# A change to a kernel

A Trainium2 kernel in raw Bass. Each change is traced through the code before it is run; then its result is given, and at the end why.

## The inputs

From the reference program:

~~~python
D_MODEL = 2048
BATCH = 1
SEQ = 256
DEPTH = 1
Q_BLOCK = 128
ROPE_THETA = 10000.0
NORM_EPS = 1e-6
MLA_HEADS = 8
MLA_NOPE_DIM = 128
MLA_ROPE_DIM = 64
MLA_V_DIM = 128
MLA_Q_LORA = 512
MLA_KV_LORA = 256
MLA_OUT = MLA_HEADS * MLA_V_DIM
DIFF_HEADS = 4
DIFF_HEAD_DIM = 128
DIFF_V_DIM = 2 * DIFF_HEAD_DIM
DIFF_W = DIFF_HEADS * 2 * DIFF_HEAD_DIM
DIFF_OUT = DIFF_HEADS * DIFF_V_DIM
MIX_WIDTH = MLA_OUT + DIFF_OUT
IN_SPLITS = (MLA_Q_LORA, MLA_KV_LORA, MLA_ROPE_DIM, DIFF_W, DIFF_W, DIFF_W)
IN_WIDTH = sum(IN_SPLITS)
MEM_TOKENS = 256
X_HEADS = 4
X_HEAD_DIM = 128
X_WIDTH = X_HEADS * X_HEAD_DIM
FFN_HIDDEN = int(math.ceil(8 * D_MODEL / 3 / 256) * 256)
PLE_DIM = 256
HEAD_DIM = 128
ATTN_HEADS = 8
RET_HEADS = 8
ATTN_WIDTH = ATTN_HEADS * HEAD_DIM
RET_WIDTH = RET_HEADS * HEAD_DIM
MIX_WIDTH_2 = ATTN_WIDTH + RET_WIDTH
IN_COLS = 3 * ATTN_WIDTH + 4 * RET_WIDTH
D_FF = -(-(8 * D_MODEL) // (3 * 256)) * 256
MOBA_BLOCK = 256
MOBA_TOPK = 3
MOBA_Q_CHUNK = 32
def setup_inputs(seed=0):
    out = dict(first_inputs(seed))
    for name, value in second_inputs(seed + 1).items():
        if name != "x":
            out[name + "_2"] = value
    return out
def setup_inputs(seed=0):
    import zlib
    import numpy as np
    out = dict(_drawn_inputs(seed))
    spreads = {}
    factors = {'g_q_lat': 8.0,
     'g_kv_lat': 8.0,
     'g_diff_sub': 3.783,
     'g_xattn': 8.0,
     'g_mem': 8.0,
     'g_ffn': 3.384,
     'q_norm_2': 8.0,
     'k_norm_2': 8.0,
     'g_ret_2': 2.997,
     'g_ple_2': 22.25,
     'b_ple_gate_2': 200.0}
    for name, (base, spread) in spreads.items():
        noise = np.random.default_rng([zlib.crc32(name.encode()), seed]).standard_normal(out[name].shape)
        drawn = base * np.exp(spread * noise) if base else spread * noise
        out[name] = __import__('jax').numpy.asarray(drawn.astype(out[name].dtype))
    for name, factor in factors.items():
        out[name] = (out[name] * factor).astype(out[name].dtype)
    return out
~~~

## The kernel

This version passes the check below. Parts that the changes do not touch are left out, as marked.

~~~python
from contextlib import ExitStack, contextmanager
import numpy as np
import concourse.bass as bass
from concourse import mybir
F32 = mybir.dt.float32
F32R = mybir.dt.float32r
I32 = mybir.dt.int32
ALU = mybir.AluOpType
ACT = mybir.ActivationFunctionType
AX = mybir.AxisListType
P = 128
T = 256
TT = T // P
D = 2048
KC = D // P
CB = 4
NB = CB * P
UK = 2
UE = UK * NB
RING = 4
MLA_H, NOPE, ROPE, Q_LAT, KV_LAT = 8, 128, 64, 512, 256
DIFF_H = 4
X_H = 4
A_H = R_H = 8
HID = 5632
PLE = 256
GROUPS = (4, 4, 3)
assert sum(GROUPS) * NB == HID and max(GROUPS) * CB <= KC
LAMBDA_INIT = 0.8 - 0.6 * 1.0
EPS = 1e-6
EPS_DIFF = 1e-5
NEG = -1e30
BCOLS = CB * T
VECTORS = (("g_mix", KC), ("g_q_lat", Q_LAT // P), ("g_kv_lat", KV_LAT // P), ("g_xattn", KC), ("g_mem", KC),
# ... lines 35 to 37 left out
VCOL = {}
for _name, _n in VECTORS:
    VCOL[_name] = sum(n for m, n in VECTORS[:len(VCOL)])
VN = sum(n for _, n in VECTORS)
VCOL["g_both"] = VN
THETA = 10000.0
ROUNDER = 1.5 * 2.0 ** 23
TWO_PI_1 = 6.28125
TWO_PI_2 = round((2 * np.pi - TWO_PI_1) * 2 ** 20) / 2 ** 20
TWO_PI_PARTS = (TWO_PI_1, TWO_PI_2, float(2 * np.pi - TWO_PI_1 - TWO_PI_2))
PI_IN = 3.1415925
C_IDENT, C_MASK, C_FREQ, C_N = 0, P, 2 * P, 2 * P + 4
U_IN = (Q_LAT + 512 + 3 * 1024) // NB * (KC // UK)
U_UQ = 3 * (Q_LAT // P // UK)
U_UKV = 4 * (KV_LAT // P // UK)
U_X = KC // UK
U_RES = D // NB * (KC // UK)
U_XO = D // NB * (CB // UK)
U_MLP = 2 * sum(GROUPS) * (KC // UK) + sum(D // NB * g * CB // UK for g in GROUPS)
U_IN2 = 14 * (KC // UK)
U_PLE = D // NB * (PLE // P // UK)
UNITS = U_IN + U_UQ + U_UKV + 2 * U_X + U_RES + U_X + U_XO + U_MLP + U_IN2 + U_RES + U_MLP + U_PLE + U_RES
AT_MEM = U_IN + U_UQ + U_UKV + RING
AT_DECAY = AT_MEM - RING + 2 * U_X + U_RES + U_X + U_XO + U_MLP + U_IN2 + RING
AT_P = AT_DECAY
N_MEM, N_DECAY, N_P = D * T // P // UE, R_H // 2, 1
RAWS = UNITS + N_MEM + N_DECAY + N_P
class Tally:
    def __init__(self):
        self.fixed, self.per, self.turn = 0, 0, None
    def add(self, n=1):
        self.fixed += n
        return self.value()
    def value(self, back=0):
        if self.turn is None:
            return self.fixed - back
        return self.turn * self.per + (self.fixed - back)
@contextmanager
def turns(engine, n, counts):
    start = {tally: tally.fixed for tally in counts}
    with engine.Fori(0, n) as turn:
        for tally, per in counts.items():
            tally.turn, tally.per = turn, per
        yield turn
    for tally, per in counts.items():
        assert tally.fixed - start[tally] == per, (tally.fixed - start[tally], per)
        tally.fixed += (n - 1) * per
        tally.turn = None
FIRST_JOBS = [("diff", h) for h in range(DIFF_H)] + [("mla", h) for h in range(MLA_H)]
CROSS_JOBS = [("cross", h) for h in range(X_H)]
SECOND_JOBS = [("ret", h) for h in range(R_H)] + [("moba", h) for h in range(A_H)]
JOBS = FIRST_JOBS + CROSS_JOBS + SECOND_JOBS
SCALE = {"mla": (NOPE + ROPE) ** -0.5, "diff": P ** -0.5, "cross": P ** -0.5, "moba": P ** -0.5}
def slot_of(n):
    return (n + (n < len(FIRST_JOBS))) % 2
def nth(n, kinds):
    return sum(kind in kinds for kind, _ in JOBS[:n + 1])
SOFT = ("diff", "mla", "cross", "moba")
KEPT = ("diff", "ret")
SPLIT = ("mla", "cross", "moba")
def outputs_at(n0, n_jobs, step):
    return [n for n in range(n0, n0 + n_jobs) if n - n0 + (1 if JOBS[n][0] == "ret" else 3) == step]
def two_blocks(nc: bass.Bass, stream, x_in, vectors, consts, tables, positions, out):
    with ExitStack() as ctx:
        def sb(name, shape, dt=F32):
            return ctx.enter_context(nc.sbuf_tensor(name, shape, dt))
        def sem(name):
            return ctx.enter_context(nc.semaphore(name))
# ... lines 106 to 113 left out
        heads = sb("heads", [P, 14 * BCOLS])
# ... lines 115 to 129 left out
        acc = ctx.enter_context(nc.psum_tensor("acc", [P, 2, BCOLS], F32))
        pt = ctx.enter_context(nc.psum_tensor("pt", [P, 2, 2 * T], F32))
        po = ctx.enter_context(nc.psum_tensor("po", [P, 2, 2 * T], F32))
# ... lines 133 to 150 left out
        hi_ready = sem("hi_ready")
# ... lines 152 to 163 left out
        head_done = sem("head_done")
        kept_ready = sem("kept_ready")
        head_split = sem("head_split")
# ... lines 167 to 170 left out
        def chunks(t, first, n=CB):
            return t[:, first * T:(first + n) * T]
        def block_of(t, b):
            return t[:, bass.ds(b * BCOLS, BCOLS)]
        def by_chunk(ap):
            return ap.rearrange("p (c t) -> p c t", c=CB)
        def over_chunks(row):
            return row.rearrange("p (o t) -> p o t", o=1).broadcast_to([P, CB, T])
        def gain(name, c):
            return vec[:, bass.ds(c + VCOL[name], 1)]
# ... lines 181 to 186 left out
        DQ, DK, DV, QN, QR, KN, MV, KR = 0, 8, 16, 24, 32, 36, 44, 52
        XK, XV, XQ = 0, 4, 8
        AQ, AK, AV, RQ, RK, RV, RG = 0, 8, 16, 24, 32, 40, 48
        PP = 0
        NU = KC // UK
        NBD = D // NB
        ROTATED_FIRST, ROTATED_SECOND = 6, 8 + 2
# ... lines 194 to 196 left out
            def load(r, slot):
                sp.dma_start(raw[:, slot, :], stream[bass.ds(r, 1)].rearrange("o p n -> (o p) n"))\
                    .then_inc(raw_landed[slot], 16)
            def load_x(b):
                sp.dma_start(block_of(x, b), block_of(x_in, b)).then_inc(x_landed[b], 16)
# ... lines 202 to 219 left out
        def _(pool):
            pool.dma_start(con[:, :], consts).then_inc(con_landed, 16)
            pool.dma_start(tmp_b[:, 0:T].bitcast(I32), positions.rearrange("(o t) -> o t", o=1).broadcast_to([P, T]))\
                .then_inc(con_landed, 16)
            pool.wait_ge(heads_ready, ROTATED_FIRST)
            pool.dma_start(tab[:, :], tables).then_inc(tab_landed, 16)
        @block.tensor
        def _(pe):
# ... lines 228 to 230 left out
            def unit_split():
                u = units.fixed - 1
                extra = (u >= AT_MEM) * N_MEM + (u >= AT_DECAY) * N_DECAY + (u >= AT_P) * N_P
                return units.value() + extra
# ... lines 235 to 271 left out
            def released(n):
                if n >= 0:
                    kind = JOBS[n][0]
                    if kind in KEPT:
                        pe.wait_ge(kept_ready, nth(n, KEPT))
                    else:
                        pe.wait_ge(head_split, nth(n, SPLIT))
            def means_read():
                if means.fixed:
                    pe.wait_ge(ms_ready, means.fixed)
# ... lines 282 to 297 left out
            def added_sums(both=False, src=tmp_c, n=NBD):
                return lambda: token_sums(src, 1, (sums_ready, seen.add(n + 1)), both=both)
            def tile_sums(n, both=False):
                return lambda: token_sums(tmp_c, n, (tile_squares, tiles.add()), both=both)
            def transposed_read():
                means_read()
                if job[0]:
                    pe.wait_ge(probsT_ready, nth(transposed[0], SOFT))
            def head_sums(src, per=1):
                pe.wait_ge(tile_squares, tiles.add())
                transposed_read()
                for h in range(4):
                    for t in range(TT):
                        for c in range(per):
                            at = (h * per + c) * T + t * P
                            last = pe.matmul(pt[:, 0, h * TT + t:h * TT + t + 1], src[:, at:at + P], ones[:, 0:1],
                                             start=h == 0 and t == 0 and c == 0, stop=c == per - 1,
                                             skip_group_check=True)
                last.then_inc(sums_done, 1)
                means.add()
            def spread():
                pe.wait_ge(inverse_ready, spreads.add())
                transposed_read()
                for h in range(4):
                    for t in range(TT):
                        at = h % 2 * T + t * P
                        last = pe.matmul(pt[:, h // 2, at:at + P],
                                         r_head[:, h * TT + t:h * TT + t + 1].broadcast_to([P, P]), ident,
                                         start=h % 2 == 0 and t == 0, stop=True, skip_group_check=True)
                last.then_inc(sums_done, 1)
                means.add()
            transposed = [-1]
            def operand_need(base):
                return lambda ki: (operand_ready, base + ki * UK // CB + 1)
            def residual(n_units, act, need=None, mid=None, peel=False):
                if mid or peel:
                    one_block(n_units, act, need=need, mid=mid)
                    one_block(n_units, act)
                with turns(pe, NBD // 2 - bool(mid or peel), {units: 2 * n_units, blocks: 2}):
                    for _ in range(2):
                        one_block(n_units, act, need=None if mid or peel else need)
# ... lines 339 to 352 left out
            def scores(n):
# ... lines 354 to 368 left out
                for comp in range(2 if kind == "diff" else 1):
                    parts = {"diff": [(DQ + 2 * h + comp, DK + 2 * h + comp)],
                             "mla": [(QN + h, KN + h), (QR + h // 2, KR + h % 2)],
                             "cross": [(XQ + h, XK + h)], "moba": [(AQ + h, AK + h)]}[kind]
# ... lines 373 to 416 left out
            def first_scores():
                assert slot_of(job[0]) == blocks.fixed % 2
                pe.wait_ge(block_taken, blocks.fixed - 1)
                pe.wait_ge(heads_ready, rotated.fixed)
                scores(job[0])
            def attend(n_jobs, at=None, after=None, started=False):
                n0 = job[0]
                pe.wait_ge(block_taken, blocks.fixed)
                for i in range(n_jobs + 3):
                    if started <= i < n_jobs:
                        scores(n0 + i)
                    if at and i in at:
                        at[i]()
                    if 2 <= i < n_jobs + 2:
                        transposes(n0 + i - 2)
                    for n in outputs_at(n0, n_jobs, i):
                        values(n)
                    if after and i in after:
                        after[i]()
# ... lines 436 to 452 left out
            def memory_keys(part, mid=None):
                if part[0] == 0:
                    pe.wait_ge(exp_ready, len(FIRST_JOBS))
                one_block(NU, norm, need=lambda ki: (raw_read, AT_MEM + ki * UK // CB + 1), mid=mid, part=part)
# ... lines 457 to 473 left out
            def both_sums():
                token_sums(tmp_c, 1, (sums_ready, seen.add(2 * NBD + 2)), both=True)
                token_sums(tmp_b, 1, bank=1, both=True)
# ... lines 477 to 489 left out
            def embedding():
                pe.wait_ge(exp_ready, nth(len(JOBS), SOFT))
                one_block(1, norm, need=lambda ki: (raw_read, AT_P + N_MEM + N_DECAY + N_P))
# ... lines 493 to 507 left out
        def _(act):
            raws, units, taken, rows, means, nmaxs = (Tally() for _ in range(6))
            job = [0]
            def take_raw():
                raws.add()
                at = raws.fixed - 1
                turn = at // RING + 1
                if raws.turn is not None:
                    turn = raws.turn * (raws.per // RING) + turn
                act.wait_ge(raw_landed[at % RING], turn * 16)
                return raw[:, at % RING, :]
            def split(n):
                for _ in range(n):
                    if units.turn is None and units.fixed == UNITS:
                        return
                    src = take_raw()
                    units.add()
                    if units.fixed > RING:
                        act.wait_ge(w_used, units.value(RING))
                    act.activation(w_hi[:, (units.fixed - 1) % RING, :], src, ACT.Copy).then_inc(w_hi_ready, 1)
            def roots(r):
                act.wait_ge(ms_ready, means.add())
                act.activation(r, r, ACT.Sqrt).then_inc(root_ready, 1)
            def split_with_root(r):
                split(NU - 2)
                roots(r)
                split(2)
            def wait_taken(n=1):
                act.wait_ge(block_taken, taken.add(n))
            def wait_rows():
                act.wait_ge(rows_ready, rows.add())
            def hi_gained(src, dst, b, name, n=CB):
                for c in range(n):
                    last = act.activation(dst[:, bass.ds(b * BCOLS + c * T, T)], src[:, c * T:(c + 1) * T], ACT.Copy,
                                          scale=gain(name, b * CB + c))
                last.then_inc(hi_ready, 1)
            def squares(src):
                act.activation(tmp_a[:, :], src, ACT.Square).then_inc(squares_ready, 1)
            def swap(half):
                for a in range(0, P, 2 * half):
                    act.activation(tmp_b[a:a + half, :], tmp_a[a + half:a + 2 * half, :], ACT.Copy)
                    last = act.activation(tmp_b[a + half:a + 2 * half, :], tmp_a[a:a + half, :], ACT.Copy)
                last.then_inc(swap_ready, 1)
            def residual_block(b, name):
                wait_taken()
                squares(block_of(x, b))
                hi_gained(block_of(x, b), norm_hi, b, name)
            def residual(n_units, name, peel=0):
                for b in range(peel):
                    split(n_units)
                    residual_block(b, name)
                with turns(act, (NBD - peel) // 2, {units: 2 * n_units, raws: 2 * n_units, taken: 2}) as i:
                    for j in range(2):
                        split(n_units)
                        residual_block(i * 2 + (j + peel), name)
            def mlp(last_gain):
                def pair(i, first=False):
                    if first:
                        split_with_root(r_main[:, 0:T])
                    else:
                        split(NU)
                    wait_taken()
                    act.activation(tmp_b[:, :], tmp_a[:, :], ACT.Sigmoid).then_inc(func_ready, 1)
                    split(NU)
                    taken.add()
                    wait_rows()
                    act.activation(block_of(mix_hi, i), tmp_b[:, :], ACT.Copy).then_inc(hi_ready, 1)
                for g, n in enumerate(GROUPS):
                    nd = n * CB // UK
                    first = int(g == 0)
                    if first:
                        pair(0, True)
                    with turns(act, n - first, {units: 2 * NU, raws: 2 * NU, taken: 2, rows: 1}) as i:
                        pair(i + first)
                    if g < len(GROUPS) - 1:
                        with turns(act, NBD // 2, {units: 2 * nd, raws: 2 * nd, taken: 2}):
                            split(2 * nd)
                            taken.add(2)
                    elif last_gain:
                        residual(nd, last_gain)
                    else:
                        for b in range(NBD):
                            split(nd)
                            wait_taken()
                            squares(block_of(x, b))
                            for c in range(CB):
                                last = act.activation(chunks(tmp_d, c, 1), chunks(x, b * CB + c, 1), ACT.Square,
                                                      scale=gain("g_final", b * CB + c))
                            last.then_inc(squares_ready, 1)
                            hi_gained(block_of(x, b), norm_hi, b, "g_both")
            def exps(n):
                kind, h = JOBS[n]
                if kind == "ret":
                    return
                if n >= 3 and JOBS[n - 3][0] in SOFT:
                    act.wait_ge(trans_done, nth(n - 3, SOFT))
                act.wait_ge(nmax_ready, nth(n, SOFT))
                prob = probs[n % 3]
                for i in range(2 * TT if kind == "diff" else TT):
                    width = (i + 1) * P if kind == "moba" else T
                    last = act.activation(prob[:, i * T:i * T + width], acc[:, slot_of(n), i * T:i * T + width], ACT.Exp,
                                          bias=nmax[:, n % 3, i:i + 1], scale=SCALE[kind],
                                          accum_out=rowsum[:, n % 3, i:i + 1])
                last.then_inc(exp_ready, 1)
            def copy_transposed(n):
                kind, h = JOBS[n]
                if kind == "ret":
                    return
                act.wait_ge(trans_done, nth(n, SOFT))
                if n >= 2:
                    act.wait_ge(head_done, n - 1)
                dst = tmp_c[:, n % 2 * 2 * T:(n % 2 + 1) * 2 * T]
                if kind == "moba":
                    act.activation(dst[:, 0:T], pt[:, n % 2, 0:T], ACT.Copy)
                    last = act.activation(dst[:, T + P:], pt[:, n % 2, T + P:], ACT.Copy)
                else:
                    last = act.activation(dst, pt[:, n % 2, :], ACT.Copy)
                last.then_inc(probsT_ready, 1)
            def keep(n):
                kind, h = JOBS[n]
                act.wait_ge(head_done, n + 1)
                if kind == "diff":
                    act.activation(chunks(heads, DQ + 2 * h, 2), po[:, n % 2, :], ACT.Copy).then_inc(kept_ready, 1)
                elif kind == "ret":
                    act.activation(chunks(heads, RQ + h, 1), po[:, n % 2, 0:T], ACT.Copy).then_inc(kept_ready, 1)
                else:
                    act.activation(chunks(mix_hi, h, 1), po[:, n % 2, 0:T], ACT.Copy).then_inc(hi_ready, 1)
            def attend(n_jobs, at=None, started=False):
                n0 = job[0]
                for i in range(n_jobs + 3):
                    if 2 <= i < n_jobs + 2:
                        copy_transposed(n0 + i - 2)
                    if started <= i < n_jobs:
                        exps(n0 + i)
                    for n in outputs_at(n0, n_jobs, i):
                        keep(n)
                    if at and i in at:
                        at[i]()
                job[0] += n_jobs
            def head_squares(src, dst, kept):
                act.wait_ge(kept_ready, kept)
                act.activation(dst, src, ACT.Square).then_inc(tile_squares, 1)
            def wait_scaled():
                act.wait_ge(ms_ready, means.add())
            def head_hi(first, src, wait=wait_scaled):
                wait()
                act.activation(chunks(mix_hi, first, src.shape[1] // T), src, ACT.Copy).then_inc(kept_hi_ready, 1)
            act.wait_ge(vec_landed, 16)
            def start_hi(b):
                act.wait_ge(x_landed[b], 16)
                hi_gained(block_of(x, b), norm_hi, b, "g_mix")
            def start_squares(b):
                if b:
                    act.wait_ge(sums_ready, b)
                squares(block_of(x, b))
            for b in range(2):
                start_hi(b)
                split(2)
            for b in range(NBD):
                if b < 2:
                    start_hi(b + 2)
                start_squares(b)
                split(1)
            wait_rows()
            act.activation(lam[:, 2:4], lam[:, 2:4], ACT.Exp).then_inc(func_ready, 1)
            split(2)
            roots(r_main[:, :])
            split(2)
            wait_taken()
            act.activation(tmp_c[:, :], tmp_a[:, :], ACT.Square).then_inc(tile_squares, 1)
            hi_gained(tmp_a, mix_hi, 0, "g_q_lat")
            split(4)
            wait_rows()
            act.activation(tab[:, :], tab[:, :], ACT.Sin).then_inc(func_ready, 1)
            split(2)
            roots(r_aux[:, 0:T])
            split(2)
            wait_taken()
            act.activation(tmp_c[:, 0:2 * T], tmp_a[:, 0:2 * T], ACT.Square).then_inc(tile_squares, 1)
            for c in range(KV_LAT // P):
                last = act.activation(chunks(mix_hi, CB + c, 1), chunks(tmp_a, c, 1), ACT.Copy,
                                      scale=gain("g_kv_lat", c))
            last.then_inc(hi_ready, 1)
            split_with_root(r_kv[:, :])
            wait_taken()
            swap(P // 2)
            for _ in range(3):
                split(NU)
                wait_taken()
                swap(P // 2)
            split(4 + 4)
            taken.add(6)
            split(2)
            wait_taken()
            swap(ROPE // 2)
            split(NU)
            taken.add(2)
            split(4)
            exps(0)
            split(4)
            def memory(m):
                hi_gained(take_raw(), norm_hi, m, "g_mem")
            attend(len(FIRST_JOBS), {
                6: lambda: head_squares(chunks(heads, DQ, 8), chunks(heads, DK, 8), DIFF_H),
                7: lambda: roots(r_head[:, :]),
                10: lambda: head_hi(8, chunks(heads, DQ, 8)),
                9: lambda: memory(0), 11: lambda: memory(1), 12: lambda: memory(2), 13: lambda: memory(3)},
                   started=True)
            split_with_root(r_aux[:, :])
            taken.add(2)
            split(NU)
            residual(NU, "g_xattn")
            split_with_root(r_main[:, 0:T])
            taken.add()
            attend(len(CROSS_JOBS))
            residual(CB // UK, "g_ffn")
            mlp(None)
            split(4)
            roots(r_aux[:, :])
            split(2)
            means.add()
            wait_rows()
            act.activation(r_main[:, :], r_main[:, :], ACT.Sqrt).then_inc(root_ready, 1)
            split(2)
            for b in range(4):
                wait_taken()
                act.activation(tmp_b[:, :], tmp_a[:, :], ACT.Square).then_inc(tile_squares, 1)
                split(2)
                roots(r_head[:, :])
                split(2)
                wait_scaled()
                swap(P // 2)
                split(4)
            taken.add(2)
            split(NU)
            with turns(act, 4, {units: NU, raws: NU, taken: 1}):
                split(NU)
                wait_taken()
                swap(P // 2)
            for b in range(2):
                split(NU)
                wait_taken()
                act.activation(tmp_b[:, :], tmp_a[:, :], ACT.Sigmoid).then_inc(func_ready, 1)
            split(2 * NU)
            taken.add(2 + NBD)
            def embedding():
                src = take_raw()
                act.activation(norm_hi[:, 0:2 * T], src[:, 0:2 * T], ACT.Copy).then_inc(hi_ready, 1)
            raws.add(N_DECAY)
            ret_kept = DIFF_H + 4
            attend(len(SECOND_JOBS), {
                4: lambda: head_squares(chunks(heads, RQ), chunks(heads, RK), ret_kept),
                5: lambda: roots(r_head[:, :]),
                8: lambda: (means.add(), head_hi(8, chunks(heads, RQ), wait_rows),
                            head_squares(chunks(heads, RQ + 4), chunks(heads, RK + 4), ret_kept + 4)),
                9: lambda: roots(r_head[:, :]),
                12: lambda: (means.add(), head_hi(12, chunks(heads, RQ + 4), wait_rows)),
                13: embedding, 17: lambda: split(1), 18: lambda: split(1)}, started=True)
            split(2)
            residual(NU, "g_ffn_2")
            mlp("g_ple_2")
            for b in range(NBD):
                if b == 0:
                    split_with_root(r_main[:, 0:T])
                else:
                    split(NU)
                wait_taken()
                for c in range(CB):
                    last = act.activation(chunks(tmp_b, c, 1), chunks(tmp_a, c, 1), ACT.Sigmoid,
                                          bias=gain("b_ple_gate_2", b * CB + c))
                last.then_inc(func_ready, 1)
            assert units.fixed == UNITS and raws.fixed == RAWS
        @block.vector
        def _(dve):
            (raws, units, ends, taken, his, squared, added, sums, roots_n, swaps, funcs, rows, own,
             kept_his, means) = (Tally() for _ in range(15))
            job = [0]
            def link(ins):
                ins.then_inc(dve_done, 1)
                dve.wait_ge(dve_done, own.add())
            def next_raw():
                raws.add()
                return raw[:, (raws.fixed - 1) % RING, :]
            def split(n):
                for _ in range(n):
                    if units.turn is None and units.fixed == UNITS:
                        return
                    src = next_raw()
                    dve.wait_ge(w_hi_ready, units.add())
                    s = (units.fixed - 1) % RING
                    dve.tensor_tensor(w_lo[:, s, :], src, w_hi[:, s, :].bitcast(F32), ALU.subtract)\
                        .then_inc(raw_read, 1)
            def block_end(n_units):
                dve.wait_ge(w_used, ends.add(n_units))
                taken.add()
                return acc[:, (taken.fixed - 1) % 2, :]
            def took(ins):
                ins.then_inc(block_taken, 1)
                dve.wait_ge(block_taken, taken.value())
            def take_scaled(n_units, dst, r):
                src = block_end(n_units)
                took(dve.tensor_tensor(by_chunk(dst), by_chunk(src), over_chunks(r[:, 0:T]), ALU.mult))
            def take_token_major(n_units, first, width, b, r):
                src = block_end(n_units)
                for t in range(TT):
                    at = first * T + t * width + b * NB
                    last = dve.tensor_scalar(heads[:, at:at + NB], src[:, t * NB:(t + 1) * NB],
                                             r[:, T + t:T + t + 1], None, ALU.mult)
                took(last)
            def take_added(n_units, b):
                src = block_end(n_units)
                took(dve.tensor_tensor(block_of(x, b), block_of(x, b), src, ALU.add))
            def root_ready_of(r):
                dve.wait_ge(root_ready, roots_n.add())
                link(dve.reciprocal(r, r))
            def mean_squares(r, src, count, eps):
                dve.wait_ge(sums_done, sums.add())
                dve.tensor_scalar(r, src, 1.0 / count, eps, ALU.mult, ALU.add).then_inc(ms_ready, 1)
                means.add()
            def head_mean_squares(count, eps):
                mean_squares(r_head[:, :], pt[:, 0, 0:4 * TT], count, eps)
            def head_inverses(factor=None):
                dve.wait_ge(root_ready, roots_n.add())
                ins = dve.reciprocal(r_head[:, :], r_head[:, :])
                if factor is not None:
                    link(ins)
                    ins = dve.tensor_scalar(r_head[:, :], r_head[:, :], factor, None, ALU.mult)
                ins.then_inc(inverse_ready, 1)
            def scaled(ins):
                ins.then_inc(ms_ready, 1)
                dve.wait_ge(ms_ready, means.add())
            def token_norm(r, count, both=False):
                w = T + TT if both else T
                mean_squares(r[:, 0:w], po[:, 0, 0:w], count, EPS)
                root_ready_of(r[:, 0:w])
            def split_with_norm(r, count, both=False, late=0):
                split(NU - 2)
                token_norm(r, count, both)
                split(2 - late)
            def add_squares(src=tmp_a, dst=tmp_c):
                dve.wait_ge(squares_ready, squared.add())
                if added.fixed:
                    dve.wait_ge(sums_ready, added.value())
                dve.tensor_tensor(dst[:, :], dst[:, :], src[:, :], ALU.add).then_inc(sums_ready, 1)
                added.add()
            def fold_squares(sums):
                dve.wait_ge(sums_ready, added.value())
                link(dve.tensor_tensor(chunks(sums, 0, 2), chunks(sums, 0, 2), chunks(sums, 2, 2), ALU.add))
                dve.tensor_tensor(chunks(sums, 0, 1), chunks(sums, 0, 1), chunks(sums, 1, 1), ALU.add)\
                    .then_inc(sums_ready, 1)
                added.add()
            def low(dst, src, hi, done=operand_ready):
                dve.wait_ge(hi_ready, his.add())
                dve.tensor_tensor(dst, src, hi.bitcast(F32), ALU.subtract).then_inc(done, 1)
            def low_gained(src, dst, b, name, n=CB, first=0, done=operand_ready):
                dve.wait_ge(hi_ready, his.add())
                dst_hi, dst_lo = dst
                for c in range(n):
                    at = bass.ds(b * BCOLS + (first + c) * T, T)
                    last = dve.scalar_tensor_tensor(out=dst_lo[:, at], in0=src[:, c * T:(c + 1) * T],
                                                    scalar=gain(name, b * CB + c), in1=dst_hi[:, at].bitcast(F32),
                                                    op0=ALU.mult, op1=ALU.subtract)
                last.then_inc(done, 1)
            def rotate(dst, cos, sin):
                dve.tensor_tensor(by_chunk(dst), by_chunk(tmp_a[:, :]), over_chunks(cos), ALU.mult)
                dve.wait_ge(swap_ready, swaps.add())
                link(dve.tensor_tensor(by_chunk(tmp_b[:, :]), by_chunk(tmp_b[:, :]), over_chunks(sin), ALU.mult))
                dve.tensor_tensor(dst, dst, tmp_b[:, :], ALU.add).then_inc(heads_ready, 1)
            def clear_sums(*which):
                for t in which:
                    link(dve.memset(t[:, :], 0.0))
            def residual_block(n_units, b, name):
                split(n_units - 1)
                take_added(n_units, b)
                split(1)
                add_squares()
                low_gained(block_of(x, b), (norm_hi, norm_lo), b, name)
            def residual(n_units, name):
                clear_sums(tmp_c)
                with turns(dve, NBD // 2, {units: 2 * n_units, raws: 2 * n_units, ends: 2 * n_units, taken: 2,
                                           squared: 2, added: 2, his: 2}) as i:
                    for j in range(2):
                        residual_block(n_units, i * 2 + j, name)
                fold_squares(tmp_c)
# ... lines 892 to 986 left out
                                                        scalar=sum_[:, t:t + 1], in1=chunks(prob, TT + t, 1),
                                                        op0=ALU.mult, op1=ALU.add)
                else:
                    for t in range(TT):
                        p = prob[:, t * T:t * T + ((t + 1) * P if kind == "moba" else T)]
                        last = dve.tensor_scalar(p, p, sum_[:, t:t + 1], None, ALU.mult)
                last.then_inc(probs_ready, 1)
            def split_head(n):
                kind, h = JOBS[n]
                if kind in SPLIT:
                    low(chunks(mix_lo, h, 1), po[:, n % 2, 0:T], chunks(mix_hi, h, 1), head_split)
            def attend(n_jobs, at=None, started=False):
                n0 = job[0]
                for i in range(n_jobs + 4):
                    if started <= i < n_jobs:
                        maxima(n0 + i)
                    if 1 + started <= i <= n_jobs:
                        normalise(n0 + i - 1)
                    for n in outputs_at(n0, n_jobs, i - 1):
                        split_head(n)
                    if at and i in at:
                        at[i]()
                job[0] += n_jobs
            def diff_scale():
                dve.wait_ge(sums_done, sums.add())
                for e in range(2):
                    o = chunks(heads, DQ, 8).rearrange("p (h e t) -> p e h t", h=DIFF_H, e=2)[:, e]
                    last = dve.scalar_tensor_tensor(out=o, in0=o, scalar=gain("g_diff_sub", e), in1=by_chunk(both_pt),
                                                    op0=ALU.mult, op1=ALU.mult)
                scaled(last)
            def ret_scale(half):
                o, g = chunks(heads, RQ + 4 * half), chunks(heads, RG + 4 * half)
                dve.wait_ge(sums_done, sums.add())
                for c in range(4):
                    last = dve.scalar_tensor_tensor(out=chunks(o, c, 1), in0=chunks(o, c, 1),
                                                    scalar=gain("g_ret_2", 4 * half + c), in1=chunks(both_pt, c, 1),
                                                    op0=ALU.mult, op1=ALU.mult)
                scaled(last)
                dve.tensor_tensor(o, o, g, ALU.mult).then_inc(rows_ready, 1)
                dve.wait_ge(rows_ready, rows.add())
            def kept_low(first, src):
                n = src.shape[1] // T
                dve.wait_ge(kept_hi_ready, kept_his.add())
                dve.tensor_tensor(chunks(mix_lo, first, n), src, chunks(mix_hi, first, n).bitcast(F32), ALU.subtract)\
                    .then_inc(operand_ready, 1)
            dve.memset(ones[:, :], 1.0)
            dve.memset(chunks(heads, KR, 1)[P // 2:P, :], 0.0)
            dve.memset(chunks(heads, KR + 1, 1)[0:P // 2, :], 0.0)
            clear_sums(tmp_c)
            dve.wait_ge(vec_landed, 16)
            dve.tensor_tensor(lam[:, 0:2], vec[:, VCOL["lambda_q1"]:VCOL["lambda_q1"] + 2],
                              vec[:, VCOL["lambda_k1"]:VCOL["lambda_k1"] + 2], ALU.mult).then_inc(lam_ready, 1)
            dve.tensor_tensor(vec[:, VCOL["g_both"]:VCOL["g_both"] + KC], vec[:, VCOL["g_final"]:VCOL["g_final"] + KC],
                              vec[:, VCOL["g_mix_2"]:VCOL["g_mix_2"] + KC], ALU.mult)
            for b in range(2):
                low_gained(block_of(x, b), (norm_hi, norm_lo), b, "g_mix")
                split(2)
            for b in range(NBD):
                if b < 2:
                    low_gained(block_of(x, b + 2), (norm_hi, norm_lo), b + 2, "g_mix")
                add_squares()
                if b == NBD - 1:
                    fold_squares(tmp_c)
                split(1)
            dve.wait_ge(sums_done, sums.add())
            dve.tensor_copy(lam[:, 2:4], po[:, 1, 0:2]).then_inc(rows_ready, 1)
            dve.wait_ge(rows_ready, rows.add())
            dve.wait_ge(con_landed, 32)
            pos, angle, turn_n = heads[:, 0:T], heads[:, BCOLS:2 * BCOLS], heads[:, 2 * BCOLS:3 * BCOLS]
            link(dve.tensor_copy(pos, tmp_b[:, 0:T].bitcast(I32)))
            for i in range(4):
                last = dve.tensor_scalar(chunks(angle, i, 1), pos, con[:, C_FREQ + i // 2:C_FREQ + i // 2 + 1], None,
                                         ALU.mult)
            link(last)
            dve.wait_ge(func_ready, funcs.add())
            link(dve.tensor_tensor(lam[:, 0:1], lam[:, 3:4], lam[:, 2:3], ALU.subtract))
            link(dve.tensor_scalar(lam[:, 0:1], lam[:, 0:1], -LAMBDA_INIT, None, ALU.add))
            split(2)
            token_norm(r_main, D, True)
            split(2)
            take_scaled(NU, tmp_a[:, :], r_main)
            low_gained(tmp_a, (mix_hi, mix_lo), 0, "g_q_lat")
            for i in range(4):
                last = dve.tensor_scalar(chunks(turn_n, i, 1), chunks(angle, i, 1), 1.0 / (2 * np.pi),
                                         0.25 if i % 2 == 0 else 0.0, ALU.mult, ALU.add)
            link(last)
            link(dve.tensor_scalar(turn_n, turn_n, ROUNDER, None, ALU.add))
            split(1)
            link(dve.tensor_scalar(turn_n, turn_n, -ROUNDER, None, ALU.add))
            for part in TWO_PI_PARTS:
                split(1)
                link(dve.scalar_tensor_tensor(out=angle, in0=turn_n, scalar=-part, in1=angle, op0=ALU.mult,
                                              op1=ALU.add))
            for i in (0, 2):
                last = dve.tensor_scalar(chunks(angle, i, 1), chunks(angle, i, 1), float(np.pi / 2), None, ALU.add)
            link(last)
            dve.tensor_scalar(tab[:, :], angle, PI_IN, -PI_IN, ALU.min, ALU.max).then_inc(rows_ready, 1)
            rows.add()
            split(2)
            token_norm(r_aux, Q_LAT)
            split(2)
            dve.wait_ge(func_ready, funcs.add())
            for i, s in enumerate((sin_w, sin_n)):
                last = dve.tensor_scalar(s, s, con[:, C_FREQ + 2 + i:C_FREQ + 3 + i], None, ALU.mult)
            link(last)
            take_scaled(NU, tmp_a[:, :], r_main)
            low_gained(tmp_a, (mix_hi, mix_lo), 0, "g_kv_lat", n=KV_LAT // P, first=CB)
            link(dve.tensor_tensor(chunks(tmp_a, 2, 2), chunks(tmp_a, 2, 2), chunks(tab, 2, 2), ALU.mult))
            for half in range(2):
                rows_ = slice(half * P // 2, (half + 1) * P // 2)
                last = dve.tensor_tensor(chunks(heads, KR + half, 1)[rows_, :], chunks(tmp_a, 2, 1)[rows_, :],
                                         chunks(tmp_a, 3, 1)[rows_, :], ALU.add)
            last.then_inc(heads_ready, 1)
            split_with_norm(r_kv, KV_LAT, True)
            take_scaled(NU, tmp_a[:, :], r_main)
            rotate(chunks(heads, DQ), cos_w, sin_w)
            for b in range(1, 4):
                split(NU)
                take_scaled(NU, tmp_a[:, :], r_main)
                rotate(chunks(heads, DQ + b * CB), cos_w, sin_w)
            for b in range(2):
                split(1)
                take_scaled(2, chunks(heads, QN + b * CB), r_aux)
                split(1)
            for b in range(2):
                split(1)
                take_scaled(1, chunks(heads, KN + b * CB), r_kv)
            for b in range(2):
                split(1)
                take_token_major(1, MV, 8 * P, b, r_kv)
            split(2)
            take_scaled(2, tmp_a[:, :], r_aux)
            rotate(chunks(heads, QR), cos_n, sin_n)
            split(NU)
            take_token_major(NU, DV, 8 * P, 0, r_main)
            split(4)
            maxima(0)
            split(2)
            normalise(0)
            split(1)
            take_token_major(NU, DV, 8 * P, 1, r_main)
            split(1)
            mem_sums, mem_squares = chunks(heads, DV), chunks(heads, DV + CB)
            def memory(m):
                src = next_raw()
                dve.wait_ge(hi_ready, his.fixed + 1)
                if m:
                    dve.wait_ge(sums_ready, added.value())
                dve.tensor_tensor(mem_squares if m else mem_sums, src, src, ALU.mult).then_inc(sums_ready, 1)
                added.add()
                if m:
                    dve.wait_ge(sums_ready, added.value())
                    dve.tensor_tensor(mem_sums, mem_sums, mem_squares, ALU.add).then_inc(sums_ready, 1)
                    added.add()
                low_gained(src, (norm_hi, norm_lo), m, "g_mem", done=raw_read)
                if m == N_MEM - 1:
                    fold_squares(mem_sums)
            attend(len(FIRST_JOBS), {
                7: lambda: head_mean_squares(2 * P, EPS_DIFF),
                8: lambda: head_inverses(1.0 - LAMBDA_INIT),
                9: diff_scale,
                10: lambda: memory(0), 12: lambda: memory(1), 13: lambda: memory(2),
                14: lambda: memory(3), 15: lambda: kept_low(8, chunks(heads, DQ, 8))}, started=True)
            split_with_norm(r_aux, D, True)
            take_scaled(NU, chunks(heads, XK), r_aux)
            split(NU)
            take_token_major(NU, XV, 4 * P, 0, r_aux)
            residual(NU, "g_xattn")
            split_with_norm(r_main, D, late=1)
            take_scaled(NU, chunks(heads, XQ), r_main)
            split(1)
            attend(len(CROSS_JOBS))
            residual(CB // UK, "g_ffn")
            mlp(None)
            split(4)
            token_norm(r_aux, D, True)
            dve.wait_ge(sums_done, sums.add())
            dve.tensor_scalar(r_main[:, :], po[:, 1, 0:T + TT], 1.0 / D, None, ALU.mult).then_inc(ms_ready, 1)
            means.add()
            link(dve.tensor_tensor(r_kv[:, :], r_aux[:, :], r_aux[:, :], ALU.mult))
            link(dve.tensor_tensor(r_main[:, :], r_main[:, :], r_kv[:, :], ALU.mult))
            dve.tensor_scalar(r_main[:, :], r_main[:, :], EPS, None, ALU.add).then_inc(rows_ready, 1)
            dve.wait_ge(rows_ready, rows.add())
            split(2)
            root_ready_of(r_main[:, :])
            link(dve.tensor_tensor(r_main[:, :], r_main[:, :], r_aux[:, :], ALU.mult))
            split(2)
            take_scaled(NU, tmp_a[:, :], r_main)
            dve.wait_ge(tab_landed, 16)
            for b in range(4):
                split(2)
                head_mean_squares(P, EPS)
                split(1)
                head_inverses()
                split(1)
                dve.wait_ge(sums_done, sums.add())
                scaled(dve.scalar_tensor_tensor(out=tmp_a[:, :], in0=tmp_a[:, :],
                                                scalar=gain("q_norm_2" if b < 2 else "k_norm_2", 0), in1=both_pt,
                                                op0=ALU.mult, op1=ALU.mult))
                split(2)
                rotate(chunks(heads, AQ + b * CB), cos_w, sin_w)
                split(2)
                if b < 3:
                    take_scaled(NU, tmp_a[:, :], r_main)
            for b in range(2):
                take_token_major(NU, AV, 8 * P, b, r_main)
                for c in range(KC // 2 * b, KC // 2 * (b + 1)):
                    xs = chunks(x, c, 1)
                    dve.scalar_tensor_tensor(out=xs, in0=xs, scalar=gain("g_final", c), in1=r_aux[:, 0:T],
                                             op0=ALU.mult, op1=ALU.mult)
                if b == 0:
                    split(NU)
            with turns(dve, 2, {units: 2 * NU, raws: 2 * NU, ends: 2 * NU, taken: 2, swaps: 2, own: 2}) as i:
                for j in range(2):
                    split(NU)
                    take_scaled(NU, tmp_a[:, :], r_main)
                    rotate(block_of(heads, i * 2 + (RQ // CB + j)), cos_n, sin_n)
            for b in range(2):
                split(NU)
                take_scaled(NU, tmp_a[:, :], r_main)
                dve.wait_ge(func_ready, funcs.add())
                dve.tensor_tensor(chunks(heads, RG + b * CB), tmp_a[:, :], tmp_b[:, :], ALU.mult)\
                    .then_inc(heads_ready, 1)
            split(NU)
            take_token_major(NU, RV, 8 * P, 0, r_main)
            split(NU - 1)
            take_token_major(NU, RV, 8 * P, 1, r_main)
            split(1)
            maxima(job[0])
            def embedding_low():
                src = next_raw()
                low(norm_lo[:, 0:2 * T], src[:, 0:2 * T], norm_hi[:, 0:2 * T], raw_read)
            def embedding(b):
                split(1)
                took(dve.tensor_copy(block_of(heads, PP // CB + b), block_end(1)))
            attend(len(SECOND_JOBS), {
                5: lambda: head_mean_squares(P, EPS),
                6: head_inverses,
                7: lambda: ret_scale(0),
                9: lambda: (kept_low(8, chunks(heads, RQ)), head_mean_squares(P, EPS)),
                10: head_inverses,
                11: lambda: ret_scale(1),
                13: lambda: kept_low(12, chunks(heads, RQ + 4)), 14: embedding_low,
                17: lambda: embedding(0), 18: lambda: embedding(1), 19: lambda: embedding(2)}, started=True)
            embedding(3)
            residual(NU, "g_ffn_2")
            mlp("g_ple_2")
            for b in range(NBD):
                if b == 0:
                    split_with_norm(r_main, D)
                else:
                    split(NU)
                take_scaled(NU, tmp_a[:, :], r_main)
                dve.wait_ge(func_ready, funcs.add())
                link(dve.tensor_tensor(tmp_b[:, :], tmp_b[:, :], block_of(heads, b), ALU.mult))
                dve.tensor_tensor(block_of(x, b), block_of(x, b), tmp_b[:, :], ALU.add).then_inc(out_ready, 1)
            assert units.fixed == UNITS and raws.fixed == RAWS
def weight_units(w, columns=None):
    if columns is not None:
        w = w[:, columns]
    k, n = w.shape
    return w.reshape(k // P // UK, UK, P, n // NB, NB).transpose(3, 0, 2, 1, 4).reshape(-1, P, UE)
def chunked(a):
    t, f = a.shape
    return a.T.reshape(f // P, P, t).transpose(1, 0, 2).reshape(P, -1)
def mlp_units(gate, up, down):
    parts, b0 = [], 0
    for n in GROUPS:
        g = weight_units(gate[:, b0 * NB:(b0 + n) * NB]).reshape(n, -1, P, UE)
        u = weight_units(up[:, b0 * NB:(b0 + n) * NB]).reshape(n, -1, P, UE)
        parts += [part for pair in zip(g, u) for part in pair]
        parts.append(weight_units(down[b0 * NB:(b0 + n) * NB]))
        b0 += n
    return parts
def by_head(start, heads, stride, first, width):
    return np.concatenate([start + h * stride + first + np.arange(width) for h in range(heads)])
def decays():
    gamma = 1.0 - 2.0 ** (-5.0 - np.arange(R_H))
    rel = np.arange(T)[None, :] - np.arange(T)[:, None]
    d = np.where(rel >= 0, gamma[:, None, None] ** np.maximum(rel, 0), 0.0) * P ** -0.5
    return d.reshape(R_H // 2, 2, TT, P, T).transpose(0, 3, 1, 2, 4).reshape(R_H // 2, P, UE).astype(np.float32)
def stream_of(a):
    rope0 = Q_LAT + KV_LAT
    rope = rope0 + np.arange(ROPE)
    partner = rope0 + (np.arange(ROPE) + ROPE // 2) % ROPE
    in_cols = np.concatenate([np.arange(rope0), rope, rope, partner, partner,
                              np.arange(rope0 + ROPE, rope0 + ROPE + 3 * 1024)])
    uq_cols = np.concatenate([by_head(0, MLA_H, NOPE + ROPE, 0, NOPE), by_head(0, MLA_H, NOPE + ROPE, NOPE, ROPE)])
    ukv_cols = np.concatenate([by_head(0, MLA_H, 2 * P, 0, P), by_head(0, MLA_H, 2 * P, P, P)])
    ukv = a["w_ukv"][0][:, ukv_cols]
    w_in = weight_units(a["w_in"][0], in_cols)
    values = len(w_in) - 2 * (KC // UK)
    in2_cols = np.concatenate([np.arange(3 * 1024 + 2048), 6 * 1024 + np.arange(1024), 5 * 1024 + np.arange(1024)])
    w_uq = weight_units(a["w_uq"][0], uq_cols)
    rotated = len(w_uq) * 2 // 3
    parts = [w_in[:values], w_uq[:rotated], weight_units(ukv), w_uq[rotated:], w_in[values:],
             weight_units(a["w_xk"][0]), weight_units(a["w_xv"][0]), weight_units(a["w_out"][0]),
             weight_units(a["w_xq"][0]), weight_units(a["w_xo"][0]),
             *mlp_units(a["w_gate"][0], a["w_up"][0], a["w_down"][0]),
             weight_units(a["w_in_2"][0], in2_cols), weight_units(a["w_ple_proj_2"][0]), weight_units(a["w_o_2"][0]),
             *mlp_units(a["w_gate_2"][0], a["w_up_2"][0], a["w_down_2"][0]),
             weight_units(a["w_ple_gate_2"][0])]
    w = np.concatenate(parts)
    assert len(w) == UNITS
    mem = chunked(a["mem"][0]).reshape(P, N_MEM, UE).transpose(1, 0, 2)
    p = chunked(a["p_2"][0, 0])
    p = np.concatenate([p, p], axis=1)[None]
    return np.concatenate([w[:AT_MEM], mem, w[AT_MEM:AT_DECAY], decays(), p, w[AT_DECAY:]])
def vectors_of(a):
    return np.concatenate([np.asarray(a[name]).reshape(n, P).T for name, n in VECTORS], axis=1)
def frequencies(dim):
    return THETA ** -(np.arange(0, dim, 2) / dim)
def constants():
    con = np.zeros((P, C_N), np.float32)
    con[:, C_IDENT:C_IDENT + P] = np.eye(P)
    con[:, C_MASK:C_MASK + P] = np.where(np.arange(P)[None, :] > np.arange(P)[:, None], NEG, 0.0)
    p = np.arange(P)
    con[:, C_FREQ] = frequencies(P)[p % (P // 2)]
    con[:, C_FREQ + 1] = frequencies(ROPE)[p % (ROPE // 2)]
    con[:, C_FREQ + 2] = np.where(p < P // 2, -1.0, 1.0)
    con[:, C_FREQ + 3] = np.where(p % ROPE < ROPE // 2, -1.0, 1.0)
    return con
def second_tables():
    sign = np.where(np.arange(P) < P // 2, -1.0, 1.0)[:, None]
    out = []
    for freq in (frequencies(P), THETA ** -np.linspace(0.0, 1.0, P // 2)):
        freq = freq.astype(np.float32)[np.arange(P) % (P // 2)][:, None]
        angle = (np.arange(T, dtype=np.float32)[None, :] * freq).astype(np.float64)
        out += [np.cos(angle), sign * np.sin(angle)]
    return np.concatenate(out, axis=1).astype(np.float32)
def kernel(**inputs):
# ... lines 1318 to 1326 left out
    for name, value in arrays.items():
        arrays[name] = value = np.ascontiguousarray(value)
        aps.append(nc.dram_tensor(name, value.shape, mybir.dt.from_np(value.dtype), kind="ExternalInput").ap())
    out = nc.dram_tensor("out", (P, KC * T), F32, kind="ExternalOutput").ap()
# ... lines 1331 to 1334 left out
~~~

## The check

Each version is built for the chip and then run in the instruction-level simulator with its race detector on. The run must end, and the outputs must be finite and agree with the reference within bounds. A version can fail by a data race, a semaphore race, a deadlock, NaN or inf, wrong values, a read of memory that it has not written, or a refusal by the build. The simulator fills memory that was never written with NaN and refuses most reads of bytes that still belong to an earlier tile.

## Change 1, to the kernel above

~~~diff
--- before.py
+++ after.py
@@ -711,7 +711,7 @@
                 6: lambda: head_squares(chunks(heads, DQ, 8), chunks(heads, DK, 8), DIFF_H),
                 7: lambda: roots(r_head[:, :]),
                 10: lambda: head_hi(8, chunks(heads, DQ, 8)),
-                9: lambda: memory(0), 11: lambda: memory(1), 12: lambda: memory(2), 13: lambda: memory(3)},
+                8: lambda: memory(0), 9: lambda: memory(1), 11: lambda: memory(2), 12: lambda: memory(3)},
                    started=True)
             split_with_root(r_aux[:, :])
             taken.add(2)
@@ -1144,9 +1144,9 @@
             attend(len(FIRST_JOBS), {
                 7: lambda: head_mean_squares(2 * P, EPS_DIFF),
                 8: lambda: head_inverses(1.0 - LAMBDA_INIT),
-                9: diff_scale,
-                10: lambda: memory(0), 12: lambda: memory(1), 13: lambda: memory(2),
-                14: lambda: memory(3), 15: lambda: kept_low(8, chunks(heads, DQ, 8))}, started=True)
+                9: lambda: (diff_scale(), memory(0)),
+                10: lambda: memory(1), 11: lambda: kept_low(8, chunks(heads, DQ, 8)),
+                12: lambda: memory(2), 13: lambda: memory(3)}, started=True)
             split_with_norm(r_aux, D, True)
             take_scaled(NU, chunks(heads, XK), r_aux)
             split(NU)
~~~

### Trace

1. Hunk 1 (ACT, first `attend`): `memory(0..3)` moves from steps 9, 11, 12, 13 to 8, 9, 11, 12. It touches raw slots, `norm_hi` blocks 0 to 3, `gain("g_mem")` and `hi_ready`. Hunk 2 (DVE, first `attend`): `memory(0..3)` moves from 10, 12, 13, 14 to 9 (after `diff_scale`), 10, 12, 13, and `kept_low(8, ...)` from 15 to 11. It touches `mem_sums` (heads chunks 16-19), `mem_squares` (20-23), `norm_lo`, `mix_lo` chunks 8-15, `sums_ready`, `raw_read`, `kept_hi_ready` and `operand_ready`. No shape or bank changes.

2. Question: does the order of `hi_ready` increments still pair with the DVE reads? ACT runs `keep(n)` at step n+3 before `at`, and MLA jobs start at n=4. Relative to the start, the increments are: step 7 k4=1; step 8 k5=2, m0=3; step 9 k6=4, m1=5; step 10 k7=6; step 11 k8=7, m2=8; step 12 k9=9, m3=10; step 13 k10=11; step 14 k11=12.

3. DVE runs `split_head(n)` at step n+4: step 8 s4=1; step 9 s5=2, m0=3; step 10 s6=4, m1=5; step 11 s7=6; step 12 s8=7, m2=8; step 13 s9=9, m3=10; step 14 s10=11; step 15 s11=12. Every number names the same item. `kept_low` uses `kept_hi_ready`, so it takes no place in this sequence. In `memory`, `his.fixed + 1` peeks at the same value that `low_gained` then adds.

4. Could the earlier waits make a cycle? DVE step 9 needs ACT step 8: `copy_transposed(6)` needs the transposes of job 6, fed by `normalise(6)` at DVE step 7; `exps(8)` needs `maxima(8)` at DVE step 8; `keep(5)` needs PE step 8. DVE `split_head(5)` has already needed that `keep`. The middle trip, DVE 10 on ACT 9, needs `maxima(9)` from DVE 9. The last, DVE 13 on ACT 12, needs `keep(9)` and the transposes of job 10, with `normalise(10)` at DVE 11. All point backwards.

5. `diff_scale` stays ahead of `memory(0)` in the tuple, so its `ms_ready` increment, for which PE waits in `means_read`, is not held behind the new `hi_ready` wait.

6. Does `kept_low` at step 11 have its producer? ACT `head_hi` is at step 10, after `wait_scaled`, which needs the `scaled(last)` of DVE step 9. ACT step 10 also needs `maxima(10)` from DVE 10 and `keep(7)`, which `split_head(7)` just needed. `kept_low` then waits on `kept_hi_ready`. Its source, heads 0-7, is final after `scaled` waits on `ms_ready`. `mix_lo` 8-15 is apart from the MLA heads' chunks 0-7.

7. Does `memory(0)` overwrite diff values still in use? `DV` is chunks 16-23, last read by the values of job 3 at PE step 6. Before `memory(0)`, DVE has passed `split_head(5)`, whose `hi_ready` came after ACT's `head_done` wait for 6. The Trainium skill's TensorE page states that matmuls complete in program order, so those reads are over.

8. Is `norm_hi` or `norm_lo` still a matmul operand? The final DV projection ran before `attend`: DVE waited for `w_used` in `block_end`, and ACT passed `keep(5)` before its step-8 write. The next user, `memory_keys`, waits for `exp_ready` 12 and `raw_read` of AT_MEM + m + 1, still raised only by `low_gained`. Where PE calls it is left out, but the four publications only come earlier.

9. Raw ring: both engines take memory raws in order, with no weight split between them inside `attend`. ACT waits for `raw_landed`; DVE reads after `hi_ready`; `raw_read` is raised after ACT's read and both DVE uses. The square precedes `low_gained` on DVE, whose pipeline is in order for operand reads, and `sums_ready` is waited for before the next step when m > 0. For m=0 the square is likewise the earlier instruction and the slot refill needs an HBM load behind the later instruction's `raw_read`. The SP lines are left out, but the count sequence is the same.

10. Same-engine sums: m=1 waits for `added.value()` before writing and again before adding; m=2 waits for the m=1 add before reusing `mem_squares`; the fold waits too. Total increments are unchanged. `operand_ready` gets its one increment earlier; memory uses `raw_read`, so no neighbouring increment changes places with it.

11. No fault was found. The riskiest access is the DVE write of `mem_sums` over `DV` at step 9, closed by `low(...)` in `split_head(5)` waiting on `hi_ready` after `act.wait_ge(head_done, n + 1)`. The shared `hi_ready` sequence also matches item by item. The forecast is a pass, with residual risk in the left-out PE calls.

Verdict before the run: it passes the check (chance of passing: 90 in 100).

### Result

The version passed the check.

## Why change 1 passed

A near version failed with a data race:

~~~text
PsumBankConflict: PSUM bank conflict (core 0): DVE READ(po) and the earlier Activation READ(po) both use PSUM bank 6, partitions 0-31, and nothing orders them: the earlier instruction is Activation instruction #172 and engine DVE is only synchronized with Activation instructions through #171.
Prior Instruction I-13857 : ACT Activation wait:S[head_done]>=7 out=[dt.float32r@mix_hi_set+512:[[4096, 128], [1, 256]]] in=[dt.float32@po_set:[[1024, 128], [1, 256]], 0, 1, 0] func=ActivationFunctionType.Copy  update:S[hi_ready]++1
[cut]
~~~

From that version to this one:

~~~diff
--- before.py
+++ after.py
@@ -1145,6 +1145,6 @@
                 7: lambda: head_mean_squares(2 * P, EPS_DIFF),
                 8: lambda: head_inverses(1.0 - LAMBDA_INIT),
-                9: diff_scale,
-                10: lambda: (memory(0), memory(1)), 11: lambda: kept_low(8, chunks(heads, DQ, 8)),
+                9: lambda: (diff_scale(), memory(0)),
+                10: lambda: memory(1), 11: lambda: kept_low(8, chunks(heads, DQ, 8)),
                 12: lambda: memory(2), 13: lambda: memory(3)}, started=True)
             split_with_norm(r_aux, D, True)
~~~

The fragile place is `hi_ready`, one semaphore raised by both `keep(n)` and `memory(m)` on ACT and counted on DVE by `his`. A count names an item only if both engines meet the items in one order.

ACT, counted from the start of `attend`: keep 4=1, keep 5=2, memory 0=3, keep 6=4, memory 1=5, keep 7=6. In the passing version `9: lambda: (diff_scale(), memory(0))` makes DVE take head 5 at 2, memory 0 at 3, then head 6 at 4.

The near version put `(memory(0), memory(1))` at 10. `split_head(6)` comes before `at[i]()` in that step, so it took count 3, which ACT's memory 0 raises, while `memory(0)` took 4. Head 6 was therefore read from `po` without waiting for keep 6. The message fits: the ACT instruction waits `S[head_done]>=7`, so n=6, and writes `mix_hi_set+512`, chunk 2, which is head h=2. DVE was synchronized only through #171, likely the last Exp of job 9, which `normalise(9)` would wait for.

The counting rule comes from the code. The conflict rule is in the message, and the Trainium skill's PSUM page agrees: ACT and DVE reads of one bank and quadrant collide too.

The trace in hindsight. Steps 2 and 3 decided it: they number the `hi_ready` increments and waits separately, and every pair recounts correctly, up to 12 on both sides. Step 11 ranks the `mem_sums` write over `DV` as riskiest and mentions the shared sequence second; the near run failed on the shared sequence. Steps 8 and 9 rested partly on left-out PE and SP lines. The pass settles in the simulator that those lines admit the earlier publications; behaviour on a chip was not run.

To carry over. When work is moved between steps on two engines that share one counting semaphore among several kinds of item, list the increments and the waits in program order and check that each number names the same item. Include the order inside a step, here `split_head` before `at[i]()`.
